# A change to a kernel

A Trainium2 kernel in Tile. Each change is traced through the code before it is run; then its result is given, and at the end why.

## The reference

~~~python
import jax, jax.numpy as jnp
from jax import lax
import numpy as np
D_MODEL = 1024
BATCH = 1
SEQ = 512
DEPTH = 2
EPS = 1e-6
CONV_WIDTH = 3
A_HEADS = 8
A_HEAD_DIM = 64
A_WIDTH = A_HEADS * A_HEAD_DIM
POOL_WINDOWS = (2, 4, 8, 16)
B_GROUPS = len(POOL_WINDOWS)
B_GROUP_DIM = 128
B_WIDTH = B_GROUPS * B_GROUP_DIM
EVEN_IN = 3 * A_WIDTH + B_WIDTH
EVEN_MIX = A_WIDTH + B_WIDTH
CHUNK = 128
C_HEADS = 8
C_HEAD_DIM = 128
C_WIDTH = C_HEADS * C_HEAD_DIM
D_FF = 2816
N_EVEN = (DEPTH + 1) // 2
N_ODD = DEPTH // 2
kernel_name = "hybrid_conv_pool_sgu_trunk"
def rms_norm(x, g):
    x32 = x.astype(jnp.float32)
    y = x32 * lax.rsqrt(jnp.mean(x32 * x32, axis=-1, keepdims=True) + EPS)
    return y.astype(x.dtype) * g
def causal_dwconv3(x, w):
    s = x.shape[1]
    xp = jnp.pad(x, ((0, 0), (CONV_WIDTH - 1, 0), (0, 0)))
    y = xp[:, 0:s] * w[0]
    for k in range(1, CONV_WIDTH):
        y = y + xp[:, k:k + s] * w[k]
    return y
def short_gated_conv(gate_b, gate_c, val, conv_w):
    return gate_b * causal_dwconv3(gate_c * val, conv_w)
def multiscale_pool(z, w_pool, pool_scale):
    b, s, _ = z.shape
    z32 = z.astype(jnp.float32).reshape(b, s, B_GROUPS, B_GROUP_DIM)
    cs = jnp.cumsum(z32, axis=1)
    pos = jnp.arange(1, s + 1, dtype=jnp.float32)[None, :, None]
    outs = []
    for g, w in enumerate(POOL_WINDOWS):
        csg = cs[:, :, g]
        shifted = jnp.pad(csg, ((0, 0), (w, 0), (0, 0)))[:, :s]
        count = jnp.minimum(pos, jnp.float32(w))
        outs.append((csg - shifted) / count - z32[:, :, g])
    pooled = jnp.stack(outs, axis=2).astype(z.dtype)
    mixed = jnp.einsum('bsgc,gcd->bsgd', pooled, w_pool)
    return mixed.reshape(b, s, B_WIDTH) * pool_scale
def chunked_spatial_gating(u, v, sgu_norm, w_spatial, b_spatial):
    b, s, _ = u.shape
    n = s // CHUNK
    vn = rms_norm(v, sgu_norm).reshape(b, n, CHUNK, C_HEADS, C_HEAD_DIM)
    mask = jnp.tril(jnp.ones((CHUNK, CHUNK), dtype=w_spatial.dtype))
    ws = w_spatial * mask
    gate = jnp.einsum('hts,bnshc->bnthc', ws, vn) + b_spatial.T[None, None, :, :, None]
    return u * gate.reshape(b, s, C_WIDTH)
def gated_conv_ffn(x, w_gate, w_up, conv_w, conv_b, w_down):
    g = jnp.einsum('bsd,df->bsf', x, w_gate)
    g = causal_dwconv3(g, conv_w) + conv_b
    up = jnp.einsum('bsd,df->bsf', x, w_up)
    return jnp.einsum('bsf,fd->bsd', jax.nn.silu(g) * up, w_down)
def setup_inputs(seed: int = 0) -> dict:
    key = jax.random.key(seed)
    ks = jax.random.split(key, 20)
    f32 = jnp.float32
    nrm = lambda k, shape, s: jax.random.normal(k, shape, f32) * s
    return {
        "x": nrm(ks[0], (BATCH, SEQ, D_MODEL), 1.0),
        "norm_mix": 1.0 + nrm(ks[1], (DEPTH, D_MODEL), 0.05),
        "norm_ffn": 1.0 + nrm(ks[2], (DEPTH, D_MODEL), 0.05),
        "final_norm": 1.0 + nrm(ks[3], (D_MODEL,), 0.05),
        "w_in_even": nrm(ks[4], (N_EVEN, D_MODEL, EVEN_IN), D_MODEL ** -0.5),
        "conv_a": nrm(ks[5], (N_EVEN, CONV_WIDTH, A_WIDTH), CONV_WIDTH ** -0.5),
        "w_pool": nrm(ks[6], (N_EVEN, B_GROUPS, B_GROUP_DIM, B_GROUP_DIM), B_GROUP_DIM ** -0.5),
        "pool_scale": 1.0 + nrm(ks[7], (N_EVEN, B_WIDTH), 0.1),
        "w_out_even": nrm(ks[8], (N_EVEN, EVEN_MIX, D_MODEL), EVEN_MIX ** -0.5),
        "w_in_odd": nrm(ks[9], (N_ODD, D_MODEL, 2 * C_WIDTH), D_MODEL ** -0.5),
        "sgu_norm": 1.0 + nrm(ks[10], (N_ODD, C_WIDTH), 0.05),
        "w_spatial": nrm(ks[11], (N_ODD, C_HEADS, CHUNK, CHUNK), CHUNK ** -0.5),
        "b_spatial": 1.0 + nrm(ks[12], (N_ODD, C_HEADS, CHUNK), 0.05),
        "w_out_odd": nrm(ks[13], (N_ODD, C_WIDTH, D_MODEL), C_WIDTH ** -0.5),
        "w_ffn_gate": nrm(ks[14], (DEPTH, D_MODEL, D_FF), D_MODEL ** -0.5),
        "w_ffn_up": nrm(ks[15], (DEPTH, D_MODEL, D_FF), D_MODEL ** -0.5),
        "conv_ffn": nrm(ks[16], (DEPTH, CONV_WIDTH, D_FF), CONV_WIDTH ** -0.5),
        "b_conv_ffn": nrm(ks[17], (DEPTH, D_FF), 0.02),
        "w_ffn_down": nrm(ks[18], (DEPTH, D_FF, D_MODEL), D_FF ** -0.5),
    }
def reference(x, norm_mix, norm_ffn, final_norm, w_in_even, conv_a, w_pool, pool_scale,
              w_out_even, w_in_odd, sgu_norm, w_spatial, b_spatial, w_out_odd,
              w_ffn_gate, w_ffn_up, conv_ffn, b_conv_ffn, w_ffn_down):
    h = x
    for layer in range(DEPTH):
        xn = rms_norm(h, norm_mix[layer])
        if layer % 2 == 0:
            i = layer // 2
            proj = jnp.einsum('bsd,de->bse', xn, w_in_even[i])
            a_b = proj[..., 0:A_WIDTH]
            a_c = proj[..., A_WIDTH:2 * A_WIDTH]
            a_v = proj[..., 2 * A_WIDTH:3 * A_WIDTH]
            z_b = proj[..., 3 * A_WIDTH:]
            y_a = short_gated_conv(a_b, a_c, a_v, conv_a[i])
            y_b = multiscale_pool(z_b, w_pool[i], pool_scale[i])
            mix = jnp.concatenate([y_a, y_b], axis=-1)
            h = h + jnp.einsum('bse,ed->bsd', mix, w_out_even[i])
        else:
            i = layer // 2
            proj = jax.nn.gelu(jnp.einsum('bsd,de->bse', xn, w_in_odd[i]), approximate=False)
            u = proj[..., :C_WIDTH]
            v = proj[..., C_WIDTH:]
            mix = chunked_spatial_gating(u, v, sgu_norm[i], w_spatial[i], b_spatial[i])
            h = h + jnp.einsum('bse,ed->bsd', mix, w_out_odd[i])
        hn = rms_norm(h, norm_ffn[layer])
        h = h + gated_conv_ffn(hn, w_ffn_gate[layer], w_ffn_up[layer], conv_ffn[layer],
                               b_conv_ffn[layer], w_ffn_down[layer])
    return rms_norm(h, final_norm)
_drawn_inputs = setup_inputs
def setup_inputs(seed=0):
    import zlib
    import numpy as np
    out = dict(_drawn_inputs(seed))
    spreads = {}
    factors = {'sgu_norm': 4.152, 'b_spatial': 2.868, 'b_conv_ffn': 5.152}
    for name, (base, spread) in spreads.items():
        noise = np.random.default_rng([zlib.crc32(name.encode()), seed]).standard_normal(out[name].shape)
        drawn = base * np.exp(spread * noise) if base else spread * noise
        out[name] = __import__('jax').numpy.asarray(drawn.astype(out[name].dtype))
    for name, factor in factors.items():
        out[name] = (out[name] * factor).astype(out[name].dtype)
    return out
~~~

## The kernel

This version passes the check below. Parts that the changes do not touch are left out, as marked.

~~~python
from contextlib import ExitStack
import concourse.bass as bass
import concourse.tile as tile
from concourse import mybir
from concourse._compat import with_exitstack
from concourse.masks import make_identity
F32 = mybir.dt.float32
F32R = mybir.dt.float32r
BF16 = mybir.dt.bfloat16
AF = mybir.ActivationFunctionType
ALU = mybir.AluOpType
PSUM = bass.MemoryType.PSUM
P = 128
D = 1024
S = 512
NK = D // P
NT = S // P
FF = 2816
NF = FF // P
# ... lines 20 to 23 left out
LINE = 64
@with_exitstack
def tile_trunk(ctx: ExitStack, tc: tile.TileContext, x, norm_mix, norm_ffn, final_norm,
# ... lines 27 to 32 left out
    cp = ctx.enter_context(tc.tile_pool(name="cp", bufs=1))
    wp = ctx.enter_context(tc.tile_pool(name="wp", bufs=1))
    tp = ctx.enter_context(tc.tile_pool(name="tp", bufs=2))
# ... lines 36 to 41 left out
    idle = tp.tile([P, 512], BF16, tag="rstd", name="idle")
# ... lines 43 to 67 left out
    def params(layer, rows_, queue=nc.sync):
        rows = sum(n for _, _, n in rows_)
        pk = cp.tile([P, P], F32, tag="pk", bufs=1, name=f"pk{layer}")
        at, views = 0, {}
# ... lines 72 to 75 left out
        ps = aux_bank(f"prm_ps{layer}")
# ... lines 77 to 86 left out
    def fetch(src, a, b, name):
        raw = wp.tile([P, a, b], F32, tag="raw", bufs=4, name=f"raw_{name}")
        nc.sync.dma_start(raw, src)
        return raw, a, b, name
# ... lines 91 to 93 left out
        hi = wp.tile([P, a, b], F32R, tag="whi", bufs=6, name=f"whi_{name}")
        lo = wp.tile([P, a, b], F32R, tag="wlo", bufs=6, name=f"wlo_{name}")
        nc.scalar.activation(lo, raw, AF.Copy, scale=-1.0)
        nc.gpsimd.dma_start(lo, raw, accum_op=ALU.add)
# ... lines 98 to 100 left out
        hi = wp.tile([P, a, b], F32R, tag="whi", bufs=6, name=f"whi_{name}")
        lo = wp.tile([P, a, b], F32R, tag="wlo", bufs=6, name=f"wlo_{name}")
# ... lines 103 to 105 left out
    def mm3(ps, lhs, rhs, start, stop, order=lambda ins: ins):
        order(nc.tensor.matmul(ps, lhs[0], rhs[0], start=start, stop=False))
        nc.tensor.matmul(ps, lhs[0], rhs[1], start=False, stop=False)
        nc.tensor.matmul(ps, lhs[1], rhs[0], start=False, stop=stop)
    def group(name, outs, ks, lhs, rhs, tail, on_done, before=None, at_end=None,
              between=None):
        banks = {}
# ... lines 113 to 115 left out
        at = -1
        for i, j in order:
            if i > at and before is not None:
                before(ks[i])
            at = max(at, i)
# ... lines 121 to 135 left out
        if at_end is not None:
# ... lines 137 to 139 left out
    pairs_ = [cp.tile([P, 2, S], F32, tag=f"h{k}", name=f"h{k}") for k in range(NK // 2)]
    h = [pairs_[k % (NK // 2)][:, k // (NK // 2)] for k in range(NK)]
    hg = [cp.tile([P, 2, S], F32R, name=f"hg{k}") for k in range(NK)]
    hg = [(t[:, 0], t[:, 1], t) for t in hg]
    def hg_k(k):
        return hg[k][:2]
    class Norm:
        def __init__(self, name, gain, apart=False):
            self.name, self.gain, self.n, self.apart = name, gain, 0, apart
            self.ssq = tp.tile([P, S], F32, tag="ssq", bufs=1, name=f"ssq_{name}")
        def add(self, k):
            g = self.gain(k)
            nc.scalar.activation(hg[k][0], h[k], AF.Copy, scale=g)
            nc.vector.scalar_tensor_tensor(hg[k][1], h[k], g, hg[k][0].bitcast(F32),
                                           op0=ALU.mult, op1=ALU.subtract)
            self.square(k)
        def square(self, k, order=lambda ins: ins):
            if self.n == 0:
                order(nc.scalar.activation(self.ssq, h[k], AF.Square))
            elif self.n == NK - 1 and self.apart:
                self.last = tp.tile([P, S], F32, tag="rstd", name=f"last_{self.name}")
                order(nc.scalar.activation(self.last, h[k], AF.Square))
            else:
                sq = tp.tile([P, S], F32, tag="sq", name=f"sq_{self.name}{k}")
                order(nc.scalar.activation(sq, h[k], AF.Square))
                nc.vector.tensor_tensor(self.ssq, self.ssq, sq, ALU.add)
            self.n += 1
# ... lines 167 to 178 left out
            r = tp.tile([P, S], F32, tag="rstd", name=f"rstd_{self.name}")
# ... lines 180 to 189 left out
            return tp.tile([P, S], F32, tag="sq", name=f"{key}_{name}")
        return tp.tile([P, LINE], F32, tag=key, bufs=1, name=f"{key}_{name}")[:, :n]
# ... lines 192 to 206 left out
    def split(pool, src, name, scale=1.0, tag="a", bufs=None):
        hi = pool.tile([P, S], F32R, tag=f"{tag}hi", bufs=bufs, name=f"{name}_hi")
        lo = pool.tile([P, S], F32R, tag=f"{tag}lo", bufs=bufs, name=f"{name}_lo")
        nc.scalar.activation(hi, src, AF.Copy, scale=scale)
        if isinstance(scale, float):
            nc.vector.tensor_tensor(lo, src, hi.bitcast(F32), ALU.subtract)
        else:
            nc.vector.scalar_tensor_tensor(lo, src, scale, hi.bitcast(F32),
                                           op0=ALU.mult, op1=ALU.subtract)
        return hi, lo
    def conv3(dst, src, w0, w1, w2):
        nc.scalar.activation(dst, src[:, 0:S], AF.Copy, scale=w0)
# ... lines 219 to 222 left out
    rows3 = cp.tile([P, NPADDED * ROW + PAD], F32, name="rows3")
    padded = [rows3[:, i * ROW : i * ROW + S + 2] for i in range(NPADDED)]
    for t in padded:
        nc.gpsimd.memset(t[:, 0:2], 0.0)
    turn = [0]
# ... lines 228 to 235 stand in the diff
                k0 = min(ks[i], ks[i + 1])
                hi, lo = weights(
                    w[k0 * P : (k0 + 2) * P, c0 : c0 + 512].rearrange("(k p) c -> p k c", p=P),
                    2, 512, f"{name}_{gi}_{k0}")
                chunks[k0], chunks[k0 + 1] = (hi, lo, 0), (hi, lo, 1)
            def lhs(k, j):
                hi, lo, n = chunks[k]
                cs = slice(j * P, (j + 1) * P)
                return hi[:, n, cs], lo[:, n, cs]
            def done(j, ps):
                k = gi * 4 + j
                nc.vector.tensor_tensor(h[k], ps, h[k], ALU.add)
                if norm is not None:
                    norm.add(k)
            group(f"{name}{gi}", range(4), ks, lhs, lambda k, j: acts[k], 4, done,
                  before if gi == 0 else None)
    prm0 = prm1 = None
    HALF = S // 2
    NP = NK // 2
# ... lines 255 to 261 stand in the diff
    def halves(hi, lo, src):
        nc.scalar.activation(hi, src, AF.Copy)
        return nc.vector.tensor_tensor(lo, src, hi.bitcast(F32), ALU.subtract)
    def split_low(hi, lo, src, by_dma):
        if not by_dma:
            return halves(hi, lo, src)
        nc.scalar.activation(lo, src, AF.Copy, scale=-1.0)
        nc.gpsimd.dma_start(lo, src, accum_op=ALU.add)
        nc.scalar.activation(hi, src, AF.Copy)
    def block_unit(name):
        return [wp.tile([P, 2, 4, P], F32R, tag=f"w{x}", bufs=6, name=f"w{x}_{name}")
                for x in ("hi", "lo")]
    def block_product(banks, name, product, weights_, mov, wide):
        at = BANK[product]
        first = at not in banks
        if first:
            banks[at] = mm_bank(f"{name}{at}")
        both, ps = banks[at], banks[at][:, :HALF]
        hi, lo = weights_
        if wide:
            terms = [(both, hi[:, kp, :], b) for kp, b in enumerate(mov)]
            terms += [(ps, lo[:, kp, :], b[:, 0]) for kp, b in enumerate(mov)]
        else:
            terms = [(ps, w[:, kp, :], b[:, i]) for kp, b in enumerate(mov)
                     for w, i in ((hi, 0), (hi, 1), (lo, 0))]
        for i, (o, l, r) in enumerate(terms):
            nc.tensor.matmul(o, l, r, start=first, skip_group_check=True,
                             stop=i == len(terms) - 1)
            first = False
        return (ps, both[:, HALF:]) if wide else ps
    def add_to(d, ps):
        for x in ps if isinstance(ps, tuple) else (ps,):
            ins = nc.vector.tensor_tensor(d, x, d, ALU.add)
        return ins
    def copy_to(d, ps):
        if isinstance(ps, tuple):
            nc.scalar.copy(d, ps[0])
# ... lines 299 to 304 stand in the diff
    def in_parts(chunks, k, raw, split=None):
        hi, lo = (split or parts)(*raw)
        for i in range(raw[1]):
            chunks[k + i] = hi[:, i, :], lo[:, i, :]
    def in_group(name, w, c0, lhs_is_weight, on_done, tail, chunks=None, before=None,
                 between=None):
        if chunks is None:
            chunks = {}
            for k in range(0, NK, 2):
                in_parts(chunks, k, in_fetch(name, w, c0, k, 2), summed if (name, k) in LOW else None)
        def wt(k, j):
            cs = slice(j * P, (j + 1) * P)
            return chunks[k][0][:, cs], chunks[k][1][:, cs]
        def wt_wide(k, j):
            return chunks[k]
        def tokens(k, j):
            cs = slice(j * P, (j + 1) * P)
            return hg[k][0][:, cs], hg[k][1][:, cs]
        if lhs_is_weight:
            group(name, range(4), list(range(NK)), wt, lambda k, j: hg_k(k), tail, on_done, before,
# ... lines 325 to 330 stand in the diff
        with tc.tile_pool(name="m0", bufs=1) as mp:
            prm_mix = params("mix", [("mix", rows_of(norm_mix[0]), NK)], nc.scalar)
            norm = Norm("m0", lambda k: prm_mix("mix", k), apart=True)
            zchunks = {}
            xt = {}
            def load(k, n):
                pool, tag, bufs = (mp, "four", 2) if k < 2 else (wp, "sum", 3)
# ... lines 338 to 342 left out
                raws[k] = in_fetch("z", w, 1536, k, n)
            raws = {}
# ... lines 345 to 358 left out
                def copy():
                    inorder(nc.vector.tensor_copy(h[k], ps))
# ... lines 361 to 384 left out
            W = S + PAD
# ... lines 386 to 423 left out
                t = mp.tile([P, 2, S], F32R, tag="mix", bufs=4, name=f"pl{g}")
# ... lines 425 to 428 left out
            wpl = mp.tile([P, 8, P], F32, tag="w4", bufs=2, name="wpl")[:, :4]
            nc.sync.dma_start(wpl, w_pool[0].rearrange("g c d -> c g d"))
            wpl_both = mp.tile([P, 8, P], F32R, tag="w4", bufs=2, name="wpl_both")
            wpl_hi, wpl_lo = wpl_both[:, :4], wpl_both[:, 4:]
            ac = {}
            def c_done(j, ps):
# ... lines 435 to 437 left out
                if j % 2 == 0:
                    ac["pair"] = mp.tile([P, 2, S], F32, tag="four", bufs=2, name=f"ac{j}")
# ... lines 440 to 444 left out
            forms, slots = {}, []
            minus = small[:, 4 : 4 + NK]
            nc.vector.tensor_scalar_mul(minus, prm_mix("mix", 0, NK), -1.0)
            def make_forms(kp):
                k, l = kp, kp + NP
                gk, gl = prm_mix("mix", k), prm_mix("mix", l)
                x = wp.tile([P, 4, HALF], F32, tag="sum", bufs=3, name=f"fx{kp}")
                t = tp.tile([P, S], F32, tag="sq", name=f"ft{kp}")[:, :HALF]
                nc.scalar.activation(t, h[l][:, B], AF.Copy, scale=gl)
                stt = nc.vector.scalar_tensor_tensor
                stt(x[:, 1], h[k][:, B], minus[:, k : k + 1], t, op0=ALU.mult, op1=ALU.add)
                stt(x[:, 0], h[k][:, A], gk, x[:, 1], op0=ALU.mult, op1=ALU.add)
                stt(x[:, 2], h[l][:, A], gl, x[:, 0], op0=ALU.mult, op1=ALU.subtract)
                nc.vector.tensor_tensor(x[:, 3], t, x[:, 0], ALU.subtract)
                if kp == 0:
                    slots.append(mp.tile([P, 4, 2, 2, HALF], F32R, tag="area", bufs=1, name="area"))
# ... lines 461 to 548 stand in the diff
                            for x in (dst, t))
                    nc.vector.tensor_tensor(d, src, m, ALU.mult)
            def v_done(j, pieces):
                p = padded_tile()
                times(p[:, 2:], ac[j], pieces)
                conv3(ac[j], p, *(prm0("ca", 4 * i + j) for i in range(3)))
                (nc.gpsimd if j in ON_POOL else nc.vector).tensor_tensor(
                    ac[j], ac[j], rstd[0], ALU.mult)
            def b_done(j, pieces):
                times(ac[j], ac[j], pieces)
                t = mp.tile([P, 2, S], F32R, tag="T", bufs=4, name=f"ya{j}")
                halves(t[:, 0], t[:, 1], ac[j])
                mix[j] = t[:, 0], t[:, 1]
            def pool_product(g):
                ps = mm_bank(f"pm{g}")
                mm3(ps, (wpl_hi[:, g, :], wpl_lo[:, g, :]), pooled[g], True, True)
                t = mp.tile([P, 2, S], F32R, tag="mix", bufs=4, name=f"yb{g}")
                psc = prm0("psc", g)
                nc.scalar.activation(t[:, 0], ps, AF.Copy, scale=psc)
# ... lines 568 to 574 stand in the diff
                    make_forms(c)
                elif what == "V":
                    in_group("av", w, 1024, True,
                             lambda j, ps: v_done(j, ((slice(0, S), ps),)), 4)
                elif what == "p":
                    pool_product(c)
                elif len(step) == 2:
                    stages[what].step(c)
                else:
                    stages[what].multiply(c, int(step[2]), step[3:] == "w")
            nxt = Norm("f0", lambda k: prm0("ffn", k), apart=True)
            project("oe", w_out_even[0], mix, [4, 5, 6, 7, 0, 1, 2, 3], nxt)
            return nxt
    PARTS = (((0, 2), 0, 2), ((4,), 2, 6), ((6, 8), 6, 10), ((10, 12), 10, 14),
             ((14, 16), 14, 18), ((18, 20), 18, 22))
    PAIRS = [k for i in range(NP) for k in (i, i + NP)]
    def ffn_weights(layer, f, order):
        cs = slice(f * P, (f + 2) * P)
# ... lines 593 to 596 left out
    class Ffn:
        def __init__(self, layer, prm, norm, ap, sums, kept=()):
            self.layer, self.prm, self.ap, self.acts = layer, prm, ap, {}
            self.norm, self.sums = norm, sums
            self.t23, self.t41 = {}, {}
            self.rows, self.kept = {}, kept
            self.added, self.last_add = {}, None
        def conv(self, t, ft):
            ap, prm, n = self.ap, self.prm, f"{self.layer}_{ft}"
            c = tp.tile([P, S], F32, tag="sq", name=f"c{n}")
# ... lines 607 to 611 left out
        def silu(self, c, ft):
            f = ft - ft % 2
            if f not in self.rows:
                self.rows[f] = self.ap.tile([P, 2, S], F32, tag="s",
# ... lines 616 to 620 left out
        def act(self, ft, s):
            if ft == NF - 2 and self.kept:
                both = wp.tile([P, 2, S], F32R, tag="sum", bufs=3, name="a_last")
                self.acts[ft] = both[:, 0, :], both[:, 1, :]
                nc.scalar.activation(both[:, 0, :], s, AF.Copy)
                nc.vector.tensor_tensor(both[:, 1, :], s, both[:, 0, :].bitcast(F32),
                                        ALU.subtract)
            elif ft not in self.kept:
                self.acts[ft] = split(self.ap, s, f"a{self.layer}_{ft}", tag="a",
                                      bufs=4 if self.layer == 0 else 3)
        def pair_weights(self, f, order, by_dma=""):
            ch = {}
            for key, half in order:
                name = f"{key}{self.layer}_{f}_{half}"
                raw = wp.tile([P, 4, 2 * P], F32, tag="raw", bufs=4, name=f"raw_{name}")
                w = (w_ffn_gate if key == "g" else w_ffn_up)[self.layer][:, f * P : (f + 2) * P]
                w = w.rearrange("(h k p) c -> p h k c", h=2, p=P)
                for h_ in range(2):
                    nc.sync.dma_start(raw.rearrange("p (k h) c -> p h k c", h=2)[:, h_],
# ... lines 640 to 657 stand in the diff
                gates = []
                for j in range(2):
                    t = padded_tile()
                    if normed:
                        nc.scalar.copy(t[:, 2:], banks[j])
# ... lines 663 to 665 left out
                    if not normed:
                        nc.vector.tensor_tensor(s, s, r, ALU.mult)
                    gates.append(s)
                for j, s in enumerate(gates):
# ... lines 670 to 672 left out
        def normalize(self, kp):
            n, r = f"{self.layer}_{kp}", self.r
            x = wp.tile([P, 2, S], F32, tag="sum", bufs=3, name=f"x{n}")
# ... lines 676 to 678 left out
            def halves(dst, src):
                nc.scalar.activation(dst[0], src, AF.Copy)
                nc.vector.tensor_tensor(dst[1], src, dst[0].bitcast(F32), ALU.subtract)
# ... lines 682 to 685 left out
            t = wp.tile([P, 4, HALF], F32, tag="sum", bufs=3, name=f"t{n}")
# ... lines 687 to 701 left out
        def moving(self, product, kp):
            if product in (1, 2, 3):
                k = kp if product == 1 else kp + NP
                c = slice(HALF, S) if product == 3 else slice(0, HALF)
                return hg[k][2][:, :, c]
            if product in (6, 7):
                return self.t23[kp][:, :, product - 6, :]
            return self.t41[kp][:, :, {4: 0, 5: 1}[product], :]
# ... lines 710 to 716 left out
        def multiply(self, banks, name, product, weights_, wide=False):
            return block_product(banks, name, product, weights_,
                                 [self.moving(product, kp) for kp in range(NP)], wide)
# ... lines 720 to 731 left out
                s12, s34 = (wp.tile([P, 2, 4, P], F32, tag="sum", bufs=3, name=f"{x}{key}_{n}")
                            for x in ("s12", "s34"))
# ... lines 734 to 758 left out
            kept = ap.tile([P, 3, HALF], F32, tag="kept", bufs=1, name=f"kept{n}")
# ... lines 760 to 766 left out
            def add(d, ps):
                for x in ps if isinstance(ps, tuple) else (ps,):
                    self.last_add = nc.vector.tensor_tensor(d, x, d, ALU.add)
# ... lines 770 to 775 left out
            def after(key, product, ps):
                if (key, product) in dst:
                    whole(dst[key, product], ps)
                elif product == 5 and (key, 7) not in pending:
                    pending[key, 5] = ps
                elif product in onto:
                    add(dst[key, onto[product]], ps)
                if (key, product) == ("u", 4):
                    if isinstance(ps, tuple):
                        d = tp.tile([P, S], F32, tag="sq", name=f"p4{n}")[:, :HALF]
                        whole(d, ps)
                        ps = d
                    pending["u", 4] = ps
                if product == 7:
                    add(dst[key, 7], pending[key, 5])
# ... lines 791 to 810 left out
        def seven(self, f, steps=None):
# ... lines 812 to 823 left out
            s23 = wp.tile([P, 2, 4, P], F32, tag="sum", bufs=3, name=f"s23_{n}")
            s14 = wp.tile([P, 2, 4, P], F32, tag="sum", bufs=3, name=f"s14_{n}")
# ... lines 826 to 843 left out
            def multiply(product):
                return self.multiply(banks, f"u{n}", product, stat[product])
# ... lines 846 to 854 left out
            kept = ap.tile([P, 3, HALF], F32, tag="kept", bufs=1, name=f"kept{n}")
            def keep(i, ps):
                nc.scalar.copy(kept[:, i, :], ps)
            def add(i, ps):
                nc.vector.tensor_tensor(kept[:, i, :], ps, kept[:, i, :], ALU.add)
            def step():
                if steps is not None:
                    next(steps)
# ... lines 863 to 887 left out
            nc.vector.tensor_tensor(s[1][:, :HALF], ps, s[1][:, :HALF], ALU.mult)
            self.act(f + 1, s[1])
            add(1, multiply(3))
            s0 = s[0].rearrange("p (a b) -> p a b", a=2)
            nc.vector.tensor_tensor(s0, kept[:, :2, :], s0, ALU.mult)
            self.act(f, s[0])
            step()
        def hidden(self, f, before=lambda i, j: None, steps=None):
            if f == 0:
                def first(i, j):
                    before(i, j)
                    if (i, j) == (1, 0):
                        self.norm.rstd_tokens()
# ... lines 901 to 907 stand in the diff
                rest()
            elif f == 2:
                self.direct(2, True, ((0, 1), (2, 3)), self.ch)()
            elif f % 4 == 2 or f == 4 or self.layer == 0:
                self.both(f)
            else:
                self.seven(f, steps)
    def ffn0(norm):
        nonlocal prm1
        with tc.tile_pool(name="f0", bufs=1) as ap:
            def sums(kp):
                return ap.tile([P, 2, 2, HALF], F32R, name=f"t23_{kp}")
            ffn = Ffn(0, prm0, norm, ap, sums)
            nxt = None
            for groups, a, b in PARTS:
                for f in groups:
                    ffn.hidden(f)
                if b == NF:
                    prm1 = params1()
                    nxt = Norm("m1", lambda k: prm1("mix", k))
                project(f"d0_{a}", w_ffn_down[0], ffn.acts, list(range(a, b)), nxt)
            return nxt
    def v_block(w, r, c, i):
        t = (wp.tile([P, 2, S], F32, tag="sum", bufs=3, name=f"v{r}{c}_{i}") if c else
             wp.tile([P, 2, S], F32, tag="raw", bufs=4, name=f"raw_v{r}{c}_{i}"))
        k = 4 * r + 2 * i
        cs = slice(D + c * S, D + (c + 1) * S)
# ... lines 935 to 944 left out
        def give(product, i, raw, by_dma=False):
# ... lines 946 to 950 left out
        sums = [mp.tile([P, 2, 4, HALF], F32R, tag="vn", bufs=4, name=f"vs{kp}")
                for kp in range(NP)]
# ... lines 953 to 957 left out
            x, y = (tp.tile([P, 2, HALF], F32, tag="rstd", name=f"vx{n}_{kp}") for n in range(2))
            t = tp.tile([P, S], F32, tag="sq", name=f"vt{kp}")[:, :HALF]
# ... lines 960 to 977 left out
        banks = {}
        def multiply(product, at, on_done):
            for i in range(2):
                first = (at, i) not in banks
                if first:
                    banks[at, i] = mm_bank(f"v{at}{i}")
                ps = banks[at, i]
                for kp in range(NP):
                    hi, lo = stat(product, kp, i)
                    whi, wlo = (x[:, kp % 2, :] for x in mov[product, kp // 2])
                    for l, r, end in ((hi, whi, False), (hi, wlo, False),
                                      (lo, whi, kp == NP - 1)):
                        nc.tensor.matmul(ps, l, r, start=first, stop=end, skip_group_check=True)
                        first = False
                on_done(i, ps)
        def row(t, half):
            return v[t][:, half * S : (half + 1) * S]
        def add(dst, ps):
            nc.vector.tensor_tensor(dst, ps, dst, ALU.add)
# ... lines 997 to 1017 left out
        for kp in range(NP):
# ... lines 1019 to 1021 left out
        last = [v_block(w, 1, 1, i) for i in range(2)]
# ... lines 1023 to 1036 left out
    def mixer1(norm):
        w = w_in_odd[0]
        with tc.tile_pool(name="m1", bufs=1) as mp:
# ... lines 1040 to 1049 left out
                wsT.append(wp.tile([P, NK, P], F32R, tag="sum", bufs=3, name="wsT_lo"))
# ... lines 1051 to 1070 left out
                sq = tp.tile([P, S], F32, tag="sq", name=f"sqv{half}_{t}")
# ... lines 1072 to 1076 left out
                    pair = pool.tile([P, 2, S], F32, tag="sum", bufs=n, name=f"u{half}_{t}")
# ... lines 1078 to 1088 left out
                hi = mp.tile([P, NT, S], F32R, tag="vn", bufs=4, name=f"vnh{half}")
                lo = mp.tile([P, NT, S], F32R, tag="vn", bufs=4, name=f"vnl{half}")
# ... lines 1091 to 1099 left out
            def spatial(j):
                ps = mm_bank(f"sp{j}")
                cs = slice(j % 4 * P, (j % 4 + 1) * P)
                mm3(ps, (wsT[0][:, j, :], wsT[1][:, j, :]),
                    (vn[j // 4][0][:, :, cs], vn[j // 4][1][:, :, cs]), True, True)
                if j % 2 == 0:
                    gt["pair"] = mp.tile([P, 2, S], F32, tag="v", bufs=4, name=f"gt{j}")
                g = by_chunk(gt["pair"][:, j % 2, :])
# ... lines 1108 to 1111 left out
            def gated(j):
                for t in range(0, NT, 2):
                    nc.vector.scalar_tensor_tensor(
                        gt[j][:, t : t + 2, :], gt[j][:, t : t + 2, :], prm1("bsp", j),
                        pairs[j // 4, t][:, :, j % 4 * P : (j % 4 + 1) * P],
# ... lines 1117 to 1132 stand in the diff
                for j in SPATIAL.get(k, ()):
                    spatial(j)
                    if j < 4:
                        gated(j)
                for j in TURNED.get(k, ()):
                    turned(j)
            in_group("u1", w, 512, False, u_done(1), 1, before=first_half)
            for j in range(4, 8):
                gated(j)
            def second_half(k):
                if 1 <= k < 4:
# ... lines 1144 to 1150 stand in the diff
            def sums(kp):
                return cp.tile([P, 2, 2, HALF], F32R, tag=f"h{kp}", name=f"t23_{kp}")
            ffn = Ffn(1, prm1, norm, ap, sums, range(2, 18))
            acts = ffn.acts
            y_all = ap.tile([P, NT, D], F32, name="y")
            y = [y_all[:, t, :] for t in range(NT)]
            ssf = ap.tile([P, NT, PAD], F32, name="ssf")
            def turn_residual(t, half):
                ps = mm_bank(f"hT{t}_{half}")
# ... lines 1160 to 1163 left out
            def before(i, j):
# ... lines 1165 to 1186 left out
                def multiply(product, at, half, c):
                    (hi, lo), (whi, wlo) = stat[product], mov[product]
                    for i in range(2):
                        first = (at, i) not in banks
                        if first:
                            banks[at, i] = mm_bank(f"{name}{at}{i}")
                        ps = banks[at, i]
                        ts_ = slice(i * P, (i + 1) * P)
                        for k in range(2):
                            for l, r, end in ((hi, whi, False), (hi, wlo, False),
                                              (lo, whi, k == 1)):
                                nc.tensor.matmul(ps, l[:, k, ts_], r[:, k, :], start=first,
                                                 stop=end, skip_group_check=True)
                                first = False
                        dst = y[2 * half + i][:, c * 512 : (c + 1) * 512]
                        nc.vector.tensor_tensor(dst, ps, dst, ALU.add)
                def t_tile(i):
                    return wp.tile([P, 2, 512], F32, tag="sum", bufs=3, name=f"t{i}_{a}")
# ... lines 1205 to 1209 left out
                s1, s2 = (tp.tile([P, 2, HALF], F32, tag="rstd", name=f"as{i}_{a}")
                          for i in range(2))
# ... lines 1212 to 1254 left out
                sq = tp.tile([P, S], F32, tag="sq", name=f"sqf{t}_{c}")[:, :n]
# ... lines 1256 to 1347 left out
~~~

## The check

Each version is built for the chip and then run in the instruction-level simulator with its race detector on. The run must end, and the outputs must be finite and agree with the reference within bounds. A version can fail by a data race, a semaphore race, a deadlock, NaN or inf, wrong values, a read of memory that it has not written, or a refusal by the build. The simulator fills memory that was never written with NaN and refuses most reads of bytes that still belong to an earlier tile. Tile gives a tile its slot at its first write; tiles of one tag take their slots in the order in which the code first writes them, while other ready work may be reordered; a deadlock over slots is found when the kernel is built. The race detector takes semaphore waits and drains, with what follows from them, as order. Queue order serves between TensorE's matmuls and transposes, except in the row-tile case below; on another engine it does not order a compute instruction's write after an earlier compute instruction's read, whatever the distance. It also counts as data races, when nothing orders them, two engines on one PSUM bank and 32-partition quadrant, reads included; two matmuls from different row tiles of one tiling mode into one bank and quadrant; and two Pool instructions in which different Q7 cores both read or both write the same 16 partitions, the cores being counted from each operand's start partition. A wait on an engine's compute instruction covers its earlier compute instructions. Most reads of SBUF or PSUM bytes last written under another tensor's name are refused, padding included.

## Change 1, to the kernel above

~~~diff
--- before.py
+++ after.py
@@ -228,8 +228,8 @@
     def padded_tile():
         turn[0] += 1
         return padded[turn[0] % NPADDED]
-    def project(name, w, acts, ks, norm, before=None):
-        for gi in range(2):
+    def project(name, w, acts, ks, norm, before=None, halves_=(0, 1)):
+        for gi in halves_:
             c0 = gi * 512
             chunks = {}
             for i in range(0, len(ks), 2):
@@ -255,7 +255,8 @@
     A, B = slice(0, HALF), slice(HALF, S)
     BANK = {1: "a", 6: "a", 7: "a", 4: "a", 5: "e", 3: "e", 2: "b"}
     LOW = (("av", 0), ("av", 2), ("av", 4), ("av", 6))
-    SUMMED = (("ab", 0, 2), ("ab", 0, 3), ("t", 0, 1), ("t", 1, 1), ("t", 2, 0), ("t", 2, 1), ("t", 3, 1))
+    AB_LOW = ((0, 2), (0, 3))
+    FORMS_LOW = (("t", 0, 1), ("t", 1, 1), ("t", 2, 0), ("t", 2, 1), ("t", 3, 1))
     ON_POOL = (0, 2, 3)
     MIX = ("t0 t1 t2 t3 V0 b0 p0 p1 p3 b0 b0 p2 b1 b1 b1 b01 "
            "b11 b05w b06 b16 b02w b07 b15w b12w b17 b04 b03w b14 b13w")
@@ -299,6 +300,81 @@
             add_to(d, ps[1])
         else:
             nc.scalar.copy(d, ps)
+    class Blocks:
+        def __init__(self, name, w, rows, c0, moving, finish, low, pool=None):
+            self.name, self.w, self.rows, self.c0 = name, w, rows, c0
+            self.moving, self.finish, self.low, self.pool = moving, finish, low, pool
+            self.kept = {}
+            self.stat, self.waits, self.raws = {}, {}, {}
+            self.banks, self.seen, self.steps = {}, {}, {}
+        def first(self, c):
+            if c % 2 == 0:
+                for d in (c, c + 1):
+                    at = self.c0 + d * 256
+                    for half in range(2):
+                        self.raws[d, half] = fetch(
+                            self.w[self.rows[half] : self.rows[half] + 512, at : at + 256]
+                            .rearrange("(k p) c -> p k c", p=P), 4, 256,
+                            f"{self.name}{d}_{half}")
+                self.a11 = block_unit(f"a11_{self.name}{c}")
+            self.banks[c], self.seen[c] = {}, set()
+            self.kept[c] = None
+        def prepare(self, c):
+            name, stat = self.name, self.stat
+            self.first(c)
+            r0, r1 = self.raws[c, 0][0], self.raws[c, 1][0]
+            hi, lo = self.a11[0][:, c % 2], self.a11[1][:, c % 2]
+            halves(hi, lo, r0[:, :, :P])
+            stat[c, 1] = hi, lo
+            s12, s34 = (wp.tile([P, 2, 4, P], F32, tag="sum", bufs=3, name=f"{x}{name}{c}")
+                        for x in ("s12", "s34"))
+            tt = nc.vector.tensor_tensor
+            tt(s12[:, 0], r0[:, :, P:], r1[:, :, P:], ALU.add)
+            tt(s12[:, 1], s12[:, 0], r0[:, :, :P], ALU.subtract)
+            hi, lo = block_unit(f"s12{name}{c}")
+            split_low(hi, lo, s12, (c, 1) in self.low)
+            stat[c, 5], stat[c, 6] = (hi[:, 0], lo[:, 0]), (hi[:, 1], lo[:, 1])
+            yield
+            tt(s34[:, 0], r0[:, :, :P], r0[:, :, P:], ALU.subtract)
+            tt(s34[:, 1], r1[:, :, :P], s12[:, 1], ALU.subtract)
+            hi, lo = (summed if (c, 2) in self.low else parts)(*self.raws[c, 1])
+            stat[c, 2], stat[c, 4] = (hi[:, :, :P], lo[:, :, :P]), (hi[:, :, P:], lo[:, :, P:])
+            yield
+            hi, lo = block_unit(f"s34{name}{c}")
+            split_low(hi, lo, s34, (c, 3) in self.low)
+            stat[c, 7], stat[c, 3] = (hi[:, 0], lo[:, 0]), (hi[:, 1], lo[:, 1])
+            yield
+        def step(self, c):
+            if c not in self.steps:
+                self.steps[c] = self.prepare(c)
+            next(self.steps[c])
+        def multiply(self, c, p, wide):
+            ps = block_product(self.banks[c], f"{self.name}{c}", p, self.stat[c, p],
+                               [self.moving(p, kp) for kp in range(NP)], wide)
+            self.after(c, p, ps)
+        def after(self, c, p, ps):
+            seen, waits = self.seen[c], self.waits
+            if self.kept[c] is None:
+                self.kept[c] = self.pool.tile([P, 4, HALF], F32, tag="w4", bufs=2,
+                                             name=f"kept_{self.name}{c}")
+            k = self.kept[c]
+            d = {1: 0, 2: 0, 6: 1, 3: 1, 7: 2, 5: 2}.get(p)
+            if p in (1, 6, 7):
+                copy_to(k[:, d], ps)
+            elif p == 4 and isinstance(ps, tuple):
+                waits[c, 4] = tp.tile([P, S], F32, tag="sq", name=f"p4{self.name}{c}")[:, :HALF]
+                copy_to(waits[c, 4], ps)
+            elif p == 4 or p == 5 and 7 not in seen:
+                waits[c, p] = ps
+            else:
+                add_to(k[:, d], ps)
+            seen.add(p)
+            if p == 7 and 5 in seen:
+                add_to(k[:, 2], waits[c, 5])
+            if p in (4, 5, 7) and {4, 5, 7} <= seen:
+                self.finish(2 * c + 1, ((B, k[:, 2]), (A, waits[c, 4])))
+            if p in (1, 2, 3, 6) and {1, 2, 3, 6} <= seen:
+                self.finish(2 * c, ((None, k[:, :2]),))
     def in_fetch(name, w, c0, k, n):
         return fetch(w[k * P : (k + n) * P, c0 : c0 + 512].rearrange("(k p) c -> p k c", p=P),
                      n, 512, f"{name}_{k}")
@@ -325,6 +401,20 @@
                   between=between)
         else:
             group(name, range(4), list(range(NK)), tokens, wt_wide, tail, on_done, before)
+    class Onto(Blocks):
+        def after(self, c, p, ps):
+            seen, k = self.seen[c], NK // 2 + 2 * c
+            row, cs = {1: (k, A), 2: (k, A), 6: (k, B), 3: (k, B), 5: (k + 1, B), 7: (k + 1, B),
+                       4: (k + 1, A)}[p]
+            add_to(h[row][:, cs], ps)
+            seen.add(p)
+            if p in (4, 5, 7) and {4, 5, 7} <= seen:
+                self.finish(k + 1)
+            if p in (1, 2, 3, 6) and {1, 2, 3, 6} <= seen:
+                self.finish(k)
+    OO = "0 0 0 1 1 01w 11w 02w 06w 1 05w 12w n0 n1 16w n2 n3 07w 03w 15w 17w 04w 14w 13w"
+    OO_LOW = ((0, 1), (0, 2), (0, 3), (1, 1), (1, 3))
+    OO_FORMS_LOW = ()
     def mixer0():
         nonlocal prm0
         w = w_in_even[0]
@@ -461,88 +551,13 @@
                 forms[kp] = [mp.tile([P, 2, 2, HALF], F32R, tag="T", bufs=4, name=f"T{kp}"),
                              slots[0][:, kp]]
                 for n, t in enumerate(forms[kp]):
-                    split_low(t[:, 0], t[:, 1], x[:, 2 * n : 2 * n + 2], ("t", kp, n) in SUMMED)
+                    split_low(t[:, 0], t[:, 1], x[:, 2 * n : 2 * n + 2], ("t", kp, n) in FORMS_LOW)
             def moving(product, kp):
                 if product in (6, 7):
                     return forms[kp][0][:, :, product - 6]
                 if product in (4, 5):
                     return forms[kp][1][:, :, product - 4]
                 return hg[kp if product == 1 else kp + NP][2][:, :, B if product == 3 else A]
-            kept = {}
-            class Stage:
-                def __init__(self, name, w, rows, c0, moving, finish):
-                    self.name, self.w, self.rows, self.c0 = name, w, rows, c0
-                    self.moving, self.finish = moving, finish
-                    self.stat, self.waits, self.raws = {}, {}, {}
-                    self.banks, self.seen, self.steps = {}, {}, {}
-                def first(self, c):
-                    if c % 2 == 0:
-                        for d in (c, c + 1):
-                            at = self.c0 + d * 256
-                            for half in range(2):
-                                self.raws[d, half] = fetch(
-                                    self.w[self.rows[half] : self.rows[half] + 512, at : at + 256]
-                                    .rearrange("(k p) c -> p k c", p=P), 4, 256,
-                                    f"{self.name}{d}_{half}")
-                        self.a11 = block_unit(f"a11_{self.name}{c}")
-                    self.banks[c], self.seen[c] = {}, set()
-                    kept[c] = None
-                def prepare(self, c):
-                    name, stat = self.name, self.stat
-                    self.first(c)
-                    r0, r1 = self.raws[c, 0][0], self.raws[c, 1][0]
-                    hi, lo = self.a11[0][:, c % 2], self.a11[1][:, c % 2]
-                    halves(hi, lo, r0[:, :, :P])
-                    stat[c, 1] = hi, lo
-                    s12, s34 = (wp.tile([P, 2, 4, P], F32, tag="sum", bufs=3, name=f"{x}{name}{c}")
-                                for x in ("s12", "s34"))
-                    tt = nc.vector.tensor_tensor
-                    tt(s12[:, 0], r0[:, :, P:], r1[:, :, P:], ALU.add)
-                    tt(s12[:, 1], s12[:, 0], r0[:, :, :P], ALU.subtract)
-                    hi, lo = block_unit(f"s12{name}{c}")
-                    split_low(hi, lo, s12, (name, c, 1) in SUMMED)
-                    stat[c, 5], stat[c, 6] = (hi[:, 0], lo[:, 0]), (hi[:, 1], lo[:, 1])
-                    yield
-                    tt(s34[:, 0], r0[:, :, :P], r0[:, :, P:], ALU.subtract)
-                    tt(s34[:, 1], r1[:, :, :P], s12[:, 1], ALU.subtract)
-                    hi, lo = (summed if (name, c, 2) in SUMMED else parts)(*self.raws[c, 1])
-                    stat[c, 2], stat[c, 4] = (hi[:, :, :P], lo[:, :, :P]), (hi[:, :, P:], lo[:, :, P:])
-                    yield
-                    hi, lo = block_unit(f"s34{name}{c}")
-                    split_low(hi, lo, s34, (name, c, 3) in SUMMED)
-                    stat[c, 7], stat[c, 3] = (hi[:, 0], lo[:, 0]), (hi[:, 1], lo[:, 1])
-                    yield
-                def step(self, c):
-                    if c not in self.steps:
-                        self.steps[c] = self.prepare(c)
-                    next(self.steps[c])
-                def multiply(self, c, p, wide):
-                    ps = block_product(self.banks[c], f"{self.name}{c}", p, self.stat[c, p],
-                                       [self.moving(p, kp) for kp in range(NP)], wide)
-                    self.after(c, p, ps)
-                def after(self, c, p, ps):
-                    seen, waits = self.seen[c], self.waits
-                    if kept[c] is None:
-                        kept[c] = mp.tile([P, 4, HALF], F32, tag="w4", bufs=2,
-                                          name=f"kept_{self.name}{c}")
-                    k = kept[c]
-                    d = {1: 0, 2: 0, 6: 1, 3: 1, 7: 2, 5: 2}.get(p)
-                    if p in (1, 6, 7):
-                        copy_to(k[:, d], ps)
-                    elif p == 4 and isinstance(ps, tuple):
-                        waits[c, 4] = tp.tile([P, S], F32, tag="sq", name=f"p4{self.name}{c}")[:, :HALF]
-                        copy_to(waits[c, 4], ps)
-                    elif p == 4 or p == 5 and 7 not in seen:
-                        waits[c, p] = ps
-                    else:
-                        add_to(k[:, d], ps)
-                    seen.add(p)
-                    if p == 7 and 5 in seen:
-                        add_to(k[:, 2], waits[c, 5])
-                    if p in (4, 5, 7) and {4, 5, 7} <= seen:
-                        self.finish(2 * c + 1, ((B, k[:, 2]), (A, waits[c, 4])))
-                    if p in (1, 2, 3, 6) and {1, 2, 3, 6} <= seen:
-                        self.finish(2 * c, ((None, k[:, :2]),))
             def times(dst, t, pieces):
                 for cs, src in pieces:
                     d, m = (x.rearrange("p (a b) -> p a b", a=2) if cs is None else x[:, cs]
@@ -568,7 +583,7 @@
                 nc.vector.scalar_tensor_tensor(t[:, 1], ps, psc, t[:, 0].bitcast(F32),
                                                op0=ALU.mult, op1=ALU.subtract)
                 mix[4 + g] = t[:, 0], t[:, 1]
-            stages = {"b": Stage("ab", w, (0, 512), 0, moving, b_done)}
+            stages = {"b": Blocks("ab", w, (0, 512), 0, moving, b_done, AB_LOW, mp)}
             for step in MIX.split():
                 what, c = step[0], int(step[1])
                 if what == "t":
@@ -640,18 +655,19 @@
                                       w[:, h_, 2 * half : 2 * half + 2])
                 ch[key, half] = (summed if key in by_dma else parts)(raw, 4, 2 * P, name)
             return ch
-        def direct(self, f, normed, sets, ch, before=lambda i, j: None):
+        def direct(self, f, normed, sets, ch, before=lambda i, j: None, ks=None):
             layer = self.layer
             banks = {}
             for js in sets:
-                for i, k in enumerate(PAIRS):
+                for i, k in enumerate(ks or PAIRS):
+                    n = 2 * (k % 2) + k // 4
                     for j in js:
                         before(i, j)
-                        hi, lo = ch["gu"[j // 2], i // 4]
+                        hi, lo = ch["gu"[j // 2], k % 4 // 2]
                         c = slice((j % 2) * P, (j % 2 + 1) * P)
                         if j not in banks:
                             banks[j] = mm_bank(f"gu{layer}_{f}_{j}")
-                        mm3(banks[j], (hi[:, i % 4, c], lo[:, i % 4, c]), hg_k(k),
+                        mm3(banks[j], (hi[:, n, c], lo[:, n, c]), hg_k(k),
                             i == 0, i == NK - 1)
             def evacuate():
                 r = self.r
@@ -901,7 +917,8 @@
                     elif (i, j) == (2, 2):
                         self.r = self.norm.rstd_spread()
                 ch = self.pair_weights(0, [("g", 0), ("u", 0), ("g", 1), ("u", 1)])
-                rest = self.direct(0, False, (range(4),), ch, first)
+                rest = self.direct(0, False, (range(4),), ch, first,
+                                   range(NK) if self.layer else None)
                 self.ch = self.pair_weights(2, [("g", 0), ("g", 1), ("u", 0), ("u", 1)], "g")
                 for kp in range(NP):
                     self.normalize(kp)
@@ -1117,16 +1134,43 @@
                         op0=ALU.add, op1=ALU.mult)
             def turned(j):
                 half, i = j // 4, j % 4
-                if i == 0:
-                    mix["t", half] = [mp.tile([P, 4, S], F32R, tag="vn", bufs=4,
-                                              name=f"mx{half}_{n}") for n in range(2)]
+                if i % 2 == 0:
+                    mix["pair"] = mp.tile([P, 2, 2, S], F32R, tag="vn", bufs=4, name=f"mx{j}")
+                    if half == 0:
+                        mix["plain"] = mp.tile([P, 2, S], F32, tag="sum", bufs=2, name=f"mf{j}")
                 ps = mm_bank(f"mT{j}")
                 for t in range(NT):
                     nc.tensor.transpose(ps[:, t * P : (t + 1) * P], gt[j][:, t, :], ident)
-                hi, lo = (x[:, i, :] for x in mix["t", half])
+                both = mix["both", j] = mix["pair"][:, :, i % 2]
+                hi, lo = both[:, 0], both[:, 1]
                 nc.scalar.activation(hi, ps, AF.Copy)
                 nc.vector.tensor_tensor(lo, ps, hi.bitcast(F32), ALU.subtract)
                 mix[j] = hi, lo
+                if half == 0:
+                    mix["f", j] = mix["plain"][:, i % 2]
+                    nc.scalar.copy(mix["f", j], ps)
+                else:
+                    mix_forms(i, mix["f", i], ps)
+            forms = {}
+            def mix_forms(kp, first, second):
+                x, y = (tp.tile([P, 2, HALF], F32, tag="rstd", name=f"ox{n}_{kp}")
+                        for n in range(2))
+                tt = nc.vector.tensor_tensor
+                tt(x[:, 1], second[:, B], first[:, B], ALU.subtract)
+                tt(x[:, 0], x[:, 1], first[:, A], ALU.add)
+                tt(y[:, 0], second[:, A], x[:, 0], ALU.subtract)
+                tt(y[:, 1], second[:, B], x[:, 0], ALU.subtract)
+                t41 = mp.tile([P, 2, 2, HALF], F32R, tag="v", bufs=4, name=f"t41_{kp}")
+                t23 = hg[4 + kp][2].rearrange("p a (b c) -> p a b c", b=2)
+                forms[kp] = t23, t41
+                for n, (t, src) in enumerate(((t23, x), (t41, y))):
+                    split_low(t[:, 0], t[:, 1], src, (kp, n) in OO_FORMS_LOW)
+            def moving(product, kp):
+                if product in (6, 7):
+                    return forms[kp][0][:, :, product - 6]
+                if product in (4, 5):
+                    return forms[kp][1][:, :, product - 4]
+                return mix["both", kp if product == 1 else kp + NP][:, :, B if product == 3 else A]
             SPATIAL = {3: (0,), 4: (1, 2), 5: (3, 4), 6: (5, 6), 7: (7,)}
             TURNED = {6: (0,), 7: (1, 2)}
             def first_half(k):
@@ -1144,7 +1188,18 @@
                     for j in ((3, 4), (5,), (6, 7))[k - 1]:
                         turned(j)
             nxt = Norm("f1", lambda k: prm1("ffn", k), apart=True)
-            project("oo", w_out_odd[0], mix, list(range(NK)), nxt, before=second_half)
+            project("oo", w_out_odd[0], mix, list(range(NK)), None, before=second_half,
+                    halves_=(0,))
+            last = Onto("ob", w_out_odd[0], (0, 512), 512, moving, nxt.add, OO_LOW)
+            for step in OO.split():
+                if step[0] == "n":
+                    nxt.add(int(step[1]))
+                    continue
+                c = int(step[0])
+                if len(step) == 1:
+                    last.step(c)
+                else:
+                    last.multiply(c, int(step[1]), step[2:] == "w")
             return nxt
     def ffn1(norm):
         with tc.tile_pool(name="f1", bufs=1) as ap:
~~~

### Trace

1. Hunks in order.
- `project` gains `halves_`.
- `SUMMED` is split into `AB_LOW` and `FORMS_LOW`.
- `Stage` moves out as `Blocks`, with `kept`, `low` and `pool` as attributes; the pool tag is still "w4".
- `Onto(Blocks)` adds products straight into `h`. `OO` lists 24 steps.
- mixer0 uses `FORMS_LOW` and `Blocks(..., AB_LOW, mp)`.
- `direct` takes `ks` and computes chunk and index from `k`. `hidden(0)` of layer 1 passes `range(NK)`.
- `turned` allocates "vn" pairs `mx{j}` and "sum" tiles `mf{j}`. `mix_forms` puts `t41` in tag "v" and `t23` over `hg[4 + kp]`.
- mixer1 ends with `project` on half 0 and `Onto` on columns 512 to 1023.

2. `halves_`: the default `(0, 1)` gives the old loop. With `(0,)` only gi = 0 runs, so `before if gi == 0` still fires. `norm` None skips `norm.add`, and `n0` to `n3` supply rows 0 to 3 later.

3. `Blocks` in mixer0: the tests `("ab", 0, 2)` and `("ab", 0, 3)` become `(0, 2)` and `(0, 3)` in `self.low`; the "t" entries move unchanged to `FORMS_LOW`. The pool is `mp`, as before. Equivalent.

4. `direct`: are the weights still matched to k? For PAIRS = 0,4,1,5,2,6,3,7, the old i // 4 and i % 4 give k=0:(0,0), k=4:(0,1), k=1:(0,2), k=5:(0,3), k=2:(1,0), k=7:(1,3). The new `k % 4 // 2` and `2 * (k % 2) + k // 4` give (0,0), (0,1), (0,2), (0,3), (1,0), and for k=7 (3 // 2 = 1, 2 + 1 = 3). Identical. `i == 0` and `i == NK - 1` still mark the ends. Closed.

5. "vn" slots, 8 KiB per tile for both shapes ([P, NT, S] and [P, 2, 2, S]). The four slots hold vnh0, vnl0, vnh1, vnl1. `mx0` comes at k = 6 and `mx2` at k = 7, after `spatial` 0 to 3 (k = 3 to 5) have read vn half 0. `mx4` and `mx6` come in `second_half`, after `spatial(7)` at k = 7. No cycle.

6. "v" slots: t41_0 comes in `turned(4)`, after `turned(0)` and `turned(1)` read gt pair 0. t41_1 follows `turned(3)`, t41_2 follows `turned(5)`, and t41_3 comes in `turned(7)` after its own transposes, which stand above `mix_forms`. No cycle.

7. "sum" for `mf0` and `mf2`: two slots of `mp`. The line choosing `pool` and `n` for `u{half}_{t}` is left out. If half 0's u tiles live there, their last readers `gated(0..3)` end by k = 5, before `mf0` at k = 6. Which half it is cannot be settled from the printed lines; nothing is concluded.

8. `mix_forms` algebra. x1 = secondB − firstB, x0 = x1 + firstA, y0 = secondA − x0, y1 = secondB − x0. mixer0 has x1 = hlB − hkB, x0 = hkA + x1, x2 = hlA − x0, x3 = hlB − x0. These match. `moving` selects 6 and 7 from t23, 4 and 5 from t41, the same layout as mixer0. `halves` writes F32R tiles from fp32 sources. Legal.

9. `Onto.after` against the bank chain. BANK puts 1, 6, 7, 4 in "a", and OO issues 01, 06, 07, 04 and 11, 16, 17, 14, so cumulative sums read out in the right order. Bank "e" gets 05 then 03, and 15 then 13. The rows (1,2 to A; 6,3 to B of k; 7,5 to B and 4 to A of k+1) agree with `Blocks.finish`. All steps are wide, so the second half of each bank accumulates alike.

10. Weight preparation: `0 0 0` runs all three yields before any product. For c = 1, `1 1` supplies products 1, 5, 6, 2, 4, and the third `1` supplies 7 and 3, before 17w and 13w. No KeyError.

11. Lifetime of `t23`: who else writes `hg[4..7]`? `t23 = hg[4 + kp][2]...` is a view of the persistent tile, and `nxt.add` as `finish` writes `hg[k][0]` and `hg[k][1]` in full: `nc.scalar.activation(hg[k][0], h[k], AF.Copy, scale=g)` and the `scalar_tensor_tensor` into `hg[k][1]`. t23 is read by products 6 and 7 of c = 0 and c = 1, so `add(4)` to `add(7)` must come after 06, 16, 07 and 17.

12. Run OO with that. 01w, 11w, 02w, 06w, 05w, 12w: c=0 has seen {1,2,6,5}. `n0`, `n1`, `n2`, `n3` write hg[0..3], which no form uses; products 1, 2 and 3 read `mix["both", ...]`. 16w reads t23 columns 0 to 255, intact. 07w reads columns 256 to 511, intact. c=0 now holds {1,2,6,5,7}.

13. 03w: c=0 has {1,2,3,6}, so `self.finish(k)` runs with k = NK // 2 + 0 = 4. That is `nxt.add(4)`, which overwrites hi and lo of hg[4], all 512 columns, with the gained row h[4]. Then 15w reads t41: fine. Then 17w calls `self.moving(7, kp)`, which for kp = 0 is `forms[0][0][:, :, 1]`, that is hg[4] columns 256 to 511. These now hold the h[4] split, not x1 of the mixer forms.

14. Could the scheduler still run 17w before the overwrite? The tile and bytes are the same, so Tile orders 17w after the earlier traced write, as a read after write. There is thus no race and no refusal: the bytes belong to `hg4` under its own name. The values are finite.

15. Effect: c = 1 product 7 uses a wrong moving operand for one of four kp terms. Bank "a" accumulates, so row 7 columns B (17) and then row 7 columns A (14, chained on 17) both take the error, of the size of the hidden values themselves. h[7] feeds f1 and the final norm. For the other rows: `add(5)` runs at 04w and `add(7)` at 14w, both after 17w, and `add(6)` follows 13w; these do no harm.

16. Ranking: the overwritten t23 is certain on every schedule and gives finite wrong values. Slot placement in step 7 is only an open question on left-out lines. Forecast: the kernel builds and runs without a race, and h row 7 is wrong, so the outputs disagree with the reference.

Verdict before the run: it gives wrong values (chance of passing: 4 in 100).

### Result

The version gave wrong values.

~~~text
output 0 (1, 512, 1024): relative error 2.665e-01 (under 2e-2 is asked for); farthest at (0, 467, 975): 2.142427444458008 for -1.6168885231018066
~~~

## Trying a fix

Step 13 found it: `03w` lets `nxt.add(4)` overwrite `hg[4]` before `17w` reads it. The farthest error, feature 975 at position 467, is in row 7, columns B, product 7's target. The repair tried here runs `17w` before `03w`; reordering `OO` needs no new storage.

~~~diff
--- before.py
+++ after.py
@@ -413,5 +413,5 @@
             if p in (1, 2, 3, 6) and {1, 2, 3, 6} <= seen:
                 self.finish(k)
-    OO = "0 0 0 1 1 01w 11w 02w 06w 1 05w 12w n0 n1 16w n2 n3 07w 03w 15w 17w 04w 14w 13w"
+    OO = "0 0 0 1 1 01w 11w 02w 06w 1 05w 12w n0 n1 16w n2 n3 07w 17w 03w 15w 04w 14w 13w"
     OO_LOW = ((0, 1), (0, 2), (0, 3), (1, 1), (1, 3))
     OO_FORMS_LOW = ()
~~~

Products 6 and 7 of both blocks now precede every `add` of rows 4 to 7. Bank "a" keeps 11, 16, 17, 14 and bank "e" keeps 15 before 13. The third `1` has already prepared the weights of 17. No tile is added and banks are first written in the same order. What remains is a second numerical fault that row 7 hid, or a left-out line that depends on the order; both seem unlikely. Chance of passing: 93 in 100.

The patched version passed the check.

The passing run confirms that issuing `17w` ahead of `03w` is enough; the patched version was not run on a chip. The patch cures the fault, since the last read of the form now precedes the write that follows it. It keeps the whole change and gives up only the earlier places of `03w` and `15w`, and with `03w` that of `add(4)`. Calling `add(4)` outside `after`, once `17w` is issued, would also mend it, so `17w` need not run before `03w` itself.

## Why change 1 failed

The rule comes from the code: an operand must still hold the form at its last read, and between a write and a read of the same bytes Tile keeps whatever order the code writes, right or wrong. Before the change `project` took its operands from `mix`, so `norm.add` could fill `hg` freely; mixer0's forms have tiles of their own. A chip would be harmed too: Tile keeps the traced order, so the same wrong operand would be read (not run).

The trace in hindsight. The forecast was right, by the real cause. Step 13 decided it, on the shared tile that step 11 had found. Step 14's absence of a race and step 15's wrong row agree with the message, which names only values, and the patched version passed with nothing but the order of `OO` altered. Step 7 left the "sum" slots open on left-out lines; the results show that no deadlock or refusal came of them.

To carry over. Where a change parks operands in a tile that a later routine rewrites, list the operand's last reader in the issue order and check that every rewrite, including one fired by a completion callback, comes after it.
